# A change to a kernel

A Trainium2 kernel in raw Bass. Each change is traced through the code before it is run; then its result is given, and at the end why.

## The inputs

From the reference program:

~~~python
D_MODEL = 1024
BATCH = 1
SEQ = 1024
DEPTH = 2
DEC_BATCH = 1
DEC_SEQ = 32
PAST_LEN = 512
CHUNK = 64
QBLOCK = 128
N_A = DEPTH // 2
N_B = DEPTH - N_A
H_A = 8
DK_A = D_MODEL // (2 * H_A)
DV_A = D_MODEL // H_A
QK_A = H_A * DK_A
V_A = H_A * DV_A
IN_A = 2 * QK_A + 2 * V_A + 2 * H_A
H_B = 8
HD_B = D_MODEL // (2 * H_B)
K_B = H_B * 2 * HD_B
V_B = H_B * 2 * HD_B
Q_B = H_B * 2 * HD_B
D_FF = 4 * D_MODEL
EPS = 1e-6
NEG_INF = -1e30
kernel_name = 'yoco_mlstm_diffattn_stream_step'
_drawn_inputs = setup_inputs
def setup_inputs(seed: int = 0) -> dict:
    key = jax.random.key(seed)
    ks = jax.random.split(key, 32)
    def nrm(k, shape, scale):
        return jax.random.normal(k, shape, jnp.float32) * scale
    return {
        'x_prompt': nrm(ks[0], (BATCH, SEQ, D_MODEL), 1.0),
        'x_sample': nrm(ks[1], (DEC_BATCH, DEC_SEQ, D_MODEL), 1.0),
        'cache_k': nrm(ks[2], (DEC_BATCH, PAST_LEN, H_B, 2, HD_B), 1.0),
        'cache_v': nrm(ks[3], (DEC_BATCH, PAST_LEN, H_B, 2 * HD_B), 1.0),
        'state_c': nrm(ks[4], (N_A, DEC_BATCH, H_A, DK_A, DV_A), 0.5),
        'state_n': nrm(ks[5], (N_A, DEC_BATCH, H_A, DK_A), 0.5),
        'state_m': nrm(ks[6], (N_A, DEC_BATCH, H_A), 1.0),
        'w_in_a': nrm(ks[7], (N_A, D_MODEL, IN_A), D_MODEL ** -0.5),
        'b_i_a': nrm(ks[8], (N_A, H_A), 0.1),
        'b_f_a': 3.0 + nrm(ks[9], (N_A, H_A), 0.5),
        'g_h_a': 1.0 + nrm(ks[10], (N_A, V_A), 0.02),
        'w_out_a': nrm(ks[11], (N_A, V_A, D_MODEL), V_A ** -0.5),
        'g_kv': 1.0 + nrm(ks[12], (D_MODEL,), 0.02),
        'w_kv': nrm(ks[13], (D_MODEL, K_B + V_B), D_MODEL ** -0.5),
        'w_q_b': nrm(ks[14], (N_B, D_MODEL, Q_B), D_MODEL ** -0.5),
        'lambda_q1': nrm(ks[15], (N_B, HD_B), 0.1),
        'lambda_k1': nrm(ks[16], (N_B, HD_B), 0.1),
        'lambda_q2': nrm(ks[17], (N_B, HD_B), 0.1),
        'lambda_k2': nrm(ks[18], (N_B, HD_B), 0.1),
        'g_sub_b': 1.0 + nrm(ks[19], (N_B, V_B), 0.02),
        'w_o_b': nrm(ks[20], (N_B, V_B, D_MODEL), V_B ** -0.5),
        'g_mix_pre': 1.0 + nrm(ks[21], (DEPTH, D_MODEL), 0.02),
        'g_mix_post': 1.0 + nrm(ks[22], (DEPTH, D_MODEL), 0.02),
        'g_ffn_pre': 1.0 + nrm(ks[23], (DEPTH, D_MODEL), 0.02),
        'g_ffn_post': 1.0 + nrm(ks[24], (DEPTH, D_MODEL), 0.02),
        'w_up': nrm(ks[25], (DEPTH, D_MODEL, D_FF), D_MODEL ** -0.5),
        'w_down': nrm(ks[26], (DEPTH, D_FF, D_MODEL), D_FF ** -0.5),
    }
def setup_inputs(seed=0):
    import zlib
    import numpy as np
    out = dict(_drawn_inputs(seed))
    spreads = {}
    factors = {'g_h_a': 3.607,
     'g_kv': 2.857,
     'lambda_k2': 3.9,
     'g_sub_b': 5.544,
     'g_mix_post': 2.903,
     'g_ffn_pre': 3.21,
     'g_ffn_post': 3.373}
    for name, (base, spread) in spreads.items():
        noise = np.random.default_rng([zlib.crc32(name.encode()), seed]).standard_normal(out[name].shape)
        drawn = base * np.exp(spread * noise) if base else spread * noise
        out[name] = __import__('jax').numpy.asarray(drawn.astype(out[name].dtype))
    for name, factor in factors.items():
        out[name] = (out[name] * factor).astype(out[name].dtype)
    return out
~~~

## The kernel

This version passes the check below. Parts that the changes do not touch are left out, as marked.

~~~python
from contextlib import ExitStack
import math
import concourse.bass as bass
from concourse import mybir
F32 = mybir.dt.float32
F32R = mybir.dt.float32r
ALU = mybir.AluOpType
ACT = mybir.ActivationFunctionType
AX = mybir.AxisListType.X
P = 128
D = 1024
KB = D // P
SEQ, DEC = 1024, 32
T = SEQ + DEC
NG = 3
G = T // NG
# ... lines 17 to 21 left out
NCH = NT + 1
NPAIR = H // 2
DFF = 4 * D
FFG = DFF // 512
# ... lines 26 to 42 left out
G_KV = G_MLP0 + 36 * FFG
G_Q = G_KV + NG * N_KV
# ... lines 45 to 50 left out
def stream_step(nc, x_prompt, x_sample, cache_k, cache_v, state_c, state_n, state_m, w_in, b_i, b_f, g_h, w_out,
# ... lines 52 to 54 left out
    with ExitStack() as ctx:
# ... lines 56 to 68 left out
        RB = sb("RB", [P, T])
# ... lines 70 to 101 left out
        with ExitStack() as sc:
# ... lines 103 to 110 left out
            MT = sb("MT", [P, 2, G], F32, sc)
            M2 = sb("M2", [P, 2, G], F32, sc)
# ... lines 113 to 137 left out
        PS = ctx.enter_context(nc.psum_tensor("PS", [P, 8, 512], F32))
        def gcol(name, k):
            j = GAINS.index(name) * KB
            return GN[:, j + k:j + k + 1] if isinstance(k, int) else GN[:, bass.ds(k + j, 1)]
        def grp(g):
            return slice(g * G, (g + 1) * G)
        def spare(e, mlp):
            if mlp:
                c = slice(2 * G, 2 * G + 256)
                return XH[:, 4 * e:4 * e + 4, c], XL[:, 4 * e:4 * e + 4, c]
            c = slice(e * G, e * G + 256)
# ... lines 149 to 151 left out
        def kv_stage(n):
            return STG[:, n % 4, :] if n % 4 < 2 else STG2[:, n % 4 - 2, :]
# ... lines 154 to 217 left out
                return AS[self.f, self.slot, c:c + w]
            def total(self, m):
                return SM[self.f, self.hp, m, self.i:self.i + 1]
            def first_map(self):
                return P0[self.f, self.third, 0:self.keys]
            def second_map(self):
                return P1[self.f, self.par, 0:self.keys]
        FILL = (2, 3, 4, 5, 6, 7)
        TAKE = (4, 6, 8)
        OUT_ROUND = (6, 7, 8)
        ATT_SET = 8
        PH = {n: i + 1 for i, n in enumerate(PHASES)}
# ... lines 230 to 239 stand in the diff
            def __init__(self, name):
                self.b, self.mlp = BOUNDS[name], name in MLP_BOUND
                if self.mlp:
                    self.order = [(o, g) for g in range(NG) for o in range(KB)]
                else:
                    self.order = [(o, g) for o in range(4) for g in range(NG)]
                    self.order += [(o, g) for g in range(NG) for o in range(4, KB)]
                self.first = 0 if self.mlp else 12
                self.per = 8 if self.mlp else 4
            def adds(self, i):
                return 21 * self.b + sum(o > 0 for o, g in self.order[:i + 1])
            def whole(self, g):
                return self.adds(self.order.index((KB - 1, g)))
            def reuse(self, i):
                o, g = self.order[i]
# ... lines 255 to 260 stand in the diff
                return range(self.steps(23)[-1] + 1, 24)
            def at(self, n):
                return self.first + (n if self.mlp else n // 2)
        @block.sync
        def _(sp):
            gains_in, consts = sem("gains_in"), sem("consts")
            for j, (w, r) in enumerate([(g_mix_pre, 0), (g_mix_post, 16), (g_ffn_pre, 32), (g_ffn_post, 48)]):
                sp.dma_start(gain_rows[r:r + 16, :], w.rearrange("l (k p) -> (l k) p", p=P)).then_inc(gains_in, 16)
            sp.dma_start(gain_rows[64:72, :], g_kv.rearrange("(k p) -> k p", p=P)).then_inc(gains_in, 16)
            sp.dma_start(gain_rows[72:80, :], g_h.rearrange("l (k p) -> (l k) p", p=P)).then_inc(gains_in, 16)
            sp.dma_start(gain_rows[80:88, :], g_sub.rearrange("l (k p) -> (l k) p", p=P)).then_inc(gains_in, 16)
            x_t = x_prompt[0].rearrange("(t p) n -> t p n", p=P)
            for j in range(4):
# ... lines 274 to 322 left out
            order = [Chunk(n // 2, n % 2) for n in range(NCH)]
            for n in range(NT):
                unit_weights(19 + n)
                chunk_loads(order[n], order[n + 1], order[n + 2] if n + 2 < NCH else None)
# ... lines 327 to 343 left out
        def _(pe):
            mm_done, bank_free, w_lo = sem("mm_done"), sem("bank_free"), sem("w_lo")
# ... lines 346 to 349 left out
            def unit(s, w_count, g0, behind=None):
                pe.wait_ge(w_lo, w_count)
                for g in range(NG):
                    bank = PS[:, 3 * s + g, 0:G]
                    pe.wait_ge(bank_free, g0 + (g + 1))
                    for k in range(KB):
                        ws = slice(k * P, k * P + P)
                        mm = three(bank, WH[:, s, ws], WL[:, s, ws], XH[:, k, grp(g)], XL[:, k, grp(g)],
                                   k == 0, k == KB - 1)
                    mm.then_inc(mm_done, 1)
# ... lines 360 to 365 left out
            def first_pair(u0, g0, split, n=2, behind=None):
                pe.wait_ge(w_lo, u0 + n)
                pe.wait_ge(bank_free, g0 + 3 * n)
                for k in range(KB):
                    pe.wait_ge(sem("x_lo"), KB * SPLITS[split] + k + 1)
                    ws = slice(k * P, k * P + P)
                    for s in range(n):
                        for g in range(NG):
                            mm = three(PS[:, 3 * s + g, 0:G], WH[:, s, ws], WL[:, s, ws], XH[:, k, grp(g)],
                                       XL[:, k, grp(g)], k == 0, k == KB - 1)
                            if k == KB - 1:
                                mm.then_inc(mm_done, 1)
                    if behind is not None:
                        behind(k)
            def sums(name, what, total, count):
                pe.wait_ge(sem(total), count)
                for c, t0, L in pieces(int(what[1])):
                    mm = pe.matmul(PS[0:L, 7, c:c + 1], SQ[:, t0:t0 + L], ones[:, :], start=True, stop=True)
                mm.then_inc(sem("tok_sum"), 1)
            def spread(name, what):
                n = stat(name, what)
                pe.wait_ge(sem("tok_pow"), n + 1)
                pe.wait_ge(sem("rb"), 3 + n)
                for p, (c, t0, L) in enumerate(pieces(int(what[1]))):
                    mm = pe.matmul(PS[:, 6, p * P:p * P + L], TV[0:L, 2, c:c + 1].to_broadcast([L, P]), ident[0:L, 0:L],
                                   start=True, stop=True)
                mm.then_inc(sem("tok_spread"), 1)
            def y_sums(name, g):
                it = Items(name)
                sums(name, f"y{g}", "yq_add", it.whole(g))
            def x_sums(name, g):
                sums(name, f"x{g}", "xq_add", 21 * BOUNDS[name] + 7 * g + 7)
            def along(name, half_item):
                for n, g in ((20, 0), (36, 1)):
                    if half_item == n:
# ... lines 401 to 407 stand in the diff
                        spread(name, "x0")
            def spread_first():
                pe.wait_ge(sem("n0_pow"), 1)
                for t in range(NCH):
                    L = P if t < NT else DEC
                    if t == NT:
                        pe.wait_ge(sem("rb"), 1)
                    mm = pe.matmul(PS[:, 6 + t // 4 % 2, (t % 4) * P:(t % 4) * P + L],
                                   TV[0:L, 2, t:t + 1].to_broadcast([L, P]), ident[0:L, 0:L], start=True, stop=True)
                    if t % 4 == 3 or t == NT:
                        mm.then_inc(sem("n0_spread"), 1)
            barrier(pe, PH["load"])
            pe.wait_ge(sem("gains_in"), 16 * 7)
# ... lines 421 to 438 left out
            for g in range(NG):
                pe.wait_ge(sem("x_lo0"), -(-(g + 1) * G // P))
                for k in range(KB):
                    mm = three(PS[0:40, 5 - g, 0:G], WGH[:, k, :], WGL[:, k, :], XH[:, k, grp(g)], XL[:, k, grp(g)],
# ... lines 443 to 506 left out
            def fill(C, g):
                s = (C.par + 1) % 2
                pe.wait_ge(w_lo, C.n + (FILL0 + 1))
                pe.wait_ge(bank_free, 3 * C.n + (RING + 3 * FILL0 + g))
                for k in range(KB):
                    ws = slice(k * P, k * P + P)
                    mm = three(PS[:, 7, 0:G], WH[:, s, ws], WL[:, s, ws], XH[:, k, grp(g)], XL[:, k, grp(g)],
                               k == 0, k == KB - 1)
                mm.then_inc(mm_done, 1)
# ... lines 516 to 528 left out
            pe.wait_ge(bank_free, RING + 3 * FILL0)
# ... lines 530 to 540 left out
            def out_last(name, u0, g0):
                for u in (2, 3):
                    unit(u % 2, u0 + u + 1, g0 + 3 * u)
                for g in range(NG):
                    for u in range(4, KB):
# ... lines 546 to 548 left out
                        pe.wait_ge(bank_free, g0 + 12 + t + 1)
                        for k in range(KB):
# ... lines 551 to 554 left out
                            mm = three(PS[:, t % 6, 0:G], wh, wl, XH[:, k, grp(g)], XL[:, k, grp(g)], k == 0, k == KB - 1)
                            if k == 3:
                                along(name, 4 * t + 2)
                        mm.then_inc(mm_done, 1)
                        along(name, 4 * t + 4)
            first_pair(U_OUT, G_OUT, "h")
            out_last("b0", U_OUT, G_OUT)
            def boundary(name, u0, g0):
                b, nu = BOUNDS[name], UNITS_AT[name]
                for g in range(NG):
                    for s in range(nu):
                        if g == 0:
                            pe.wait_ge(w_lo, u0 + s + 1)
                        pe.wait_ge(bank_free, g0 + nu * g + s + 1)
                        for k in range(KB):
                            if s == 0:
                                pe.wait_ge(sem("bx_lo"), 24 * b + 8 * g + k + 1)
                            ws = slice(k * P, k * P + P)
                            wh, wl = (WH[:, s, ws], WL[:, s, ws]) if s < 2 else spare_block(s - 2 if name == "b1" else s, k)
                            mm = three(PS[:, (nu * g + s) % 6, 0:G], wh, wl, XH[:, k, grp(g)], XL[:, k, grp(g)],
                                       k == 0, k == KB - 1)
                            if (g, s, k) == (0, 0, 5):
# ... lines 577 to 585 stand in the diff
                    if g == 0:
                        x_sums(name, 2)
                    if g == 1:
                        spread(name, "x2")
                if name == "b1":
                    unit(0, u0 + 5, g0 + 12, last_stat)
                else:
                    unit(1, u0 + 4, g0 + 9, last_stat)
            def mlp(l, u0, g0):
                def group(j, first=False):
                    for m in range(4 if first else 0, 4):
                        unit(m % 2, 8 * j + (u0 + m + 1), 36 * j + (g0 + 3 * m))
                    for d in range(4):
                        s = d % 2
                        pe.wait_ge(w_lo, 8 * j + (u0 + 5 + d))
                        for b in range(2):
                            for g in range(NG):
                                pe.wait_ge(bank_free, 36 * j + (g0 + 12 + 6 * d + 3 * b + g + 1))
                                for k in range(4):
# ... lines 605 to 608 left out
                                    mm = three(PS[:, 3 * b + g, 0:G], WH[:, s, ws], WL[:, s, ws],
                                               HH[:, k, grp(g)], HL[:, k, grp(g)], k == 0, k == 3)
                                mm.then_inc(mm_done, 1)
# ... lines 612 to 614 left out
                j, name = FFG - 1, ("b1", "b3")[l]
                for m in range(4):
                    unit(m % 2, 8 * j + (u0 + m + 1), 36 * j + (g0 + 3 * m))
                for g in range(NG):
                    for d in range(4):
                        for b in range(2):
# ... lines 621 to 623 left out
                            pe.wait_ge(bank_free, 36 * j + (g0 + 12 + i + 1))
                            for k in range(4):
# ... lines 626 to 632 left out
                                mm = three(PS[:, i % 6, 0:G], wh, wl, HH[:, k, grp(g)], HL[:, k, grp(g)], k == 0, k == 3)
                            mm.then_inc(mm_done, 1)
                            along(name, 2 * i + 2)
            boundary("b0", U_MLP0, G_MLP0)
            mlp(0, U_MLP0, G_MLP0)
            boundary("b1", U_KV, G_KV)
            def row_op(q):
                v, r = q // 3, q % 3
                pe.wait_ge(bank_free, RING + G_KV + (9 + v if v < 4 else 3 * v + 3))
                pe.wait_ge(sem("kv_rows"), max(q - 1, 0))
                if r == 2:
                    mm = pe.transpose(PS[0:DEC, 6 + q % 2, 0:P], kv_stage(v)[:, SEQ:T], ident[:, :])
                else:
                    for t in range(4):
                        c = (4 * r + t) * P
                        mm = pe.transpose(PS[:, 6 + q % 2, t * P:t * P + P], kv_stage(v)[:, c:c + P], ident[:, :])
# ... lines 649 to 654 left out
            for n in range(5, N_KV - 1):
                unit(n % 2, U_KV + n + 1, G_KV + 3 * n, rows_behind(n))
            n = N_KV - 1
            pe.wait_ge(w_lo, U_KV + n + 1)
            pe.wait_ge(bank_free, G_KV + 3 * n + 3)
            for k in range(KB):
                ws = slice(k * P, k * P + P)
                for g in range(NG):
                    mm = three(PS[:, 3 + g, 0:G], WH[:, 1, ws], WL[:, 1, ws], XH[:, k, grp(g)], XL[:, k, grp(g)],
                               k == 0, k == KB - 1)
                    if k == KB - 1:
                        mm.then_inc(mm_done, 1)
# ... lines 667 to 675 left out
            def att_scores(t, first):
# ... lines 677 to 679 left out
                if t.i == 0:
                    pe.wait_ge(bank_free, 3 * t.h + (RING + G_Q + 3))
# ... lines 682 to 732 left out
            def att_fill(q, t):
                s = (t.hp + 1) % 2
                i0 = 12 * FILL.index(t.i)
# ... lines 736 to 740 left out
                if i0 % 24 == 0:
                    pe.wait_ge(bank_free, 6 * q + (RING + unit0 + g))
                for k in range((i0 % 24) // 3, (i0 % 24) // 3 + 4):
                    ws = slice(k * P, k * P + P)
                    mm = three(PS[:, 7, 0:G], WH[:, s, ws], WL[:, s, ws], XH[:, k, grp(g)], XL[:, k, grp(g)],
                               k == 0, k == KB - 1)
                if i0 % 24 == 12:
                    mm.then_inc(mm_done, 1)
            def att_cache(q, t):
                pe.wait_ge(sem("ck_in"), 32 * q + (16 * t.hp + 16))
                pe.wait_ge(bank_free, 6 * q + (RING + G_Q + 3 * (t.hp + 1)))
# ... lines 752 to 754 left out
            def att_turn_of_loop(q, first=False, last=False):
                for m in range(TPT + (3 if last else 0)):
# ... lines 757 to 761 left out
                    if m < TPT and t.i in OUT_ROUND and not (first and t.hp == 0):
                        att_out(t.h - 1, 1 - t.hp, OUT_ROUND.index(t.i), t.n - 3)
# ... lines 764 to 767 left out
                    if not (first and m < 3):
                        o = Tile(q, m - 3)
                        if m < TPT and t.i in OUT_ROUND and not (first and t.hp == 0):
                            pe.wait_ge(sem("a_otc"), 3 * t.h + (OUT_ROUND.index(t.i) - 2))
# ... lines 772 to 781 left out
            out_last("b2", U_WO, G_WO)
            boundary("b2", U_MLP1, G_MLP1)
            mlp(1, U_MLP1, G_MLP1)
            def out_rows(t):
                L = P if t < NT else DEC
                pe.wait_ge(sem("x_new"), 72 + 8 * (-(-(t * P + L) // G)))
                if t < 3:
                    pe.wait_ge(bank_free, RING + G_MLP1 + 36 * FFG)
# ... lines 790 to 799 left out
            y_sums("b3", 2)
            out_rows(2)
            spread("b3", "y2")
# ... lines 803 to 805 left out
        def _(act):
            mm_done, bank_free, w_hi = sem("mm_done"), sem("bank_free"), sem("w_hi")
            def split_hi(s, u2, g):
                act.wait_ge(sem(f"w_in{s}"), 16 * u2 + 16)
                if g is not None:
                    act.wait_ge(mm_done, g)
                act.activation(WH[:, s, :], WR[:, s, :], ACT.Copy).then_inc(w_hi, 1)
            def split_spare(e, u2, g, mlp):
                act.wait_ge(sem(f"w_in{e % 2}"), 16 * u2 + 16)
                act.wait_ge(mm_done, g)
                act.activation(spare(e, mlp)[0], raw_in(e % 2), ACT.Copy).then_inc(w_hi, 1)
            def take_first():
                for b, c in enumerate((slice(0, 512), slice(512, SEQ), slice(SEQ, T))):
                    act.wait_ge(sem("n0_spread"), b + 1)
                    act.activation(RB[:, c], PS[:, 6 + b % 2, 0:c.stop - c.start], ACT.Copy).then_inc(sem("rb"), 1)
            def take_rms(name, what):
                act.wait_ge(sem("tok_spread"), stat(name, what) + 1)
                act.activation(RB[:, grp(int(what[1]))], PS[:, 6, 0:G], ACT.Copy).then_inc(sem("rb"), 1)
            def square(it, i, freed):
                o, g = it.order[i]
                ps = PS[:, i % 6, 0:G]
                if it.mlp:
                    act.wait_ge(bank_free, freed + i + 1)
                else:
                    act.wait_ge(mm_done, freed - RING + i + 1)
                if it.reuse(i) is not None:
                    act.wait_ge(sem("yq_add"), it.reuse(i))
                act.activation(SQ[:, grp(g)] if o == 0 else STG[:, o % 2, grp(g)], Y[:, o, grp(g)] if it.mlp else ps,
                               ACT.Square).then_inc(sem("squared"), 1)
                if not it.mlp:
                    act.activation(Y[:, o, grp(g)], ps, ACT.Copy).then_inc(bank_free, 1)
            def x_step(name, j, pre):
                b, g, k = BOUNDS[name], j // KB, j % KB
                act.wait_ge(sem("x_new"), 24 * b + j + 1)
                act.activation(XH[:, k, grp(g)], X[:, k, grp(g)], ACT.Copy, scale=gcol(pre, k)).then_inc(sem("bx_hi"), 1)
                if k >= 3:
                    act.wait_ge(sem("xq_add"), 21 * b + 7 * g + k - 2)
                act.activation(SQ[:, grp(g)] if k == 0 else STG[:, k % 2, grp(g)], X[:, k, grp(g)], ACT.Square)\
                    .then_inc(sem("squared_x"), 1)
            def last_pass(name, pre, freed, u0, done):
                it = Items(name)
# ... lines 847 to 853 stand in the diff
                    if pre and i == it.at(18):
                        split_hi(0, u0 // 2, done[0])
# ... lines 856 to 870 stand in the diff
            act.activation(GN[:, :], PS[:, 7, 0:88], ACT.Copy).then_inc(sem("gains"), 1)
            def weights_hi():
                split_hi(0, 0, None)
                act.wait_ge(sem("wg_in"), 16)
                act.wait_ge(sem("wg_zero"), 2)
                act.activation(WGH[:, :, 0:8], WG[:, :, 0:8], ACT.Copy).then_inc(sem("wg_hi"), 1)
                act.activation(WGH[:, :, 32:40], WG[:, :, 8:16], ACT.Copy).then_inc(sem("wg_hi"), 1)
            def tile(t):
                return (slice(t * P, t * P + P), P) if t < NT else (slice(SEQ, T), DEC)
            def x_tile(t):
                c, L = tile(t)
                act.wait_ge(sem(f"x_in{t % 4}"), 16 * (t // 4) + 16)
                if t:
# ... lines 884 to 903 left out
            def stored_unit(i, s, n3, dst):
                act.wait_ge(bank_free, n3 + (RING + 3))
# ... lines 906 to 1027 left out
            def out_dense(name, g0, u0, pre, u1, g1):
# ... lines 1029 to 1037 left out
                last_pass(name, pre, RING + g0, u1, (g0 + 21, g0 + 22))
            act.wait_ge(sem("st_out"), 128)
            act.wait_ge(sem("m_st"), 32)
            out_dense("b0", G_OUT, U_OUT, "ffn_pre0", U_MLP0, G_MLP0)
            def mlp(l, u0, g0):
                def half(j, n, m, g):
                    act.wait_ge(bank_free, RING + 36 * j + (g0 + n + 1))
                    act.activation(HH[:, m, grp(g)], MT[:, n % 2, :], ACT.Square).then_inc(sem("h_hi"), 1)
                def up(j, first=False):
                    if first:
                        for n in range(9):
                            if n == 6:
                                split_hi(1, u0 // 2 + 1, g0 + 8)
                                take_rms(("b0", "b2")[l], "x2")
# ... lines 1052 to 1069 left out
                last_pass(("b1", "b3")[l], ("kv", None)[l], RING + g1, (U_KV, None)[l], (g1 + 18, g1 + 20))
            mlp(0, U_MLP0, G_MLP0)
# ... lines 1072 to 1090 left out
            def keys_out(n):
                act.wait_ge(bank_free, RING + G_KV + (9 + n if n < 4 else 3 * n + 3))
                store(n % 4, kT_s[n], kv_stage(n), "kt_st")
            def queries_in(k):
                act.wait_ge(sem("kv_last"), k + 1) if k < KB - 1 else act.wait_ge(mm_done, G_KV + 3 * N_KV)
# ... lines 1096 to 1107 left out
            split_hi(0, U_KV // 2 + 2, G_KV + 9)
            split_hi(1, U_KV // 2 + 2, G_KV + 10)
            take_rms("b1", "x2")
            for n in range(4):
                keys_out(n)
            for n in range(4, N_KV - 1):
# ... lines 1114 to 1117 left out
                split_hi(n % 2, (U_KV + n) // 2 + 1, G_KV + 3 * n + 3)
# ... lines 1119 to 1132 left out
            split_hi(1, (U_KV + N_KV) // 2, G_KV + 3 * N_KV)
# ... lines 1134 to 1192 left out
            def att_turn_of_loop(q, first=False, last=False):
                for m in range(TPT + (2 if last else 0)):
# ... lines 1195 to 1198 left out
                    if out:
                        if t.i == OUT_ROUND[0]:
                            act.wait_ge(sem("o_st"), 16 * (t.h - 1))
                        att_out(t.h - 1, OUT_ROUND.index(t.i), OTS)
# ... lines 1203 to 1221 left out
            out_dense("b2", G_WO, U_WO, "ffn_pre1", U_MLP1, G_MLP1)
            mlp(1, U_MLP1, G_MLP1)
# ... lines 1224 to 1230 left out
            take_rms("b3", "y2")
# ... lines 1232 to 1234 left out
        def _(dve):
            mm_done, bank_free, w_hi, w_lo = sem("mm_done"), sem("bank_free"), sem("w_hi"), sem("w_lo")
# ... lines 1237 to 1239 left out
            def split_spare(e, u1, mlp):
                dve.wait_ge(w_hi, u1)
                hi, lo = spare(e, mlp)
                dve.tensor_tensor(lo, raw_in(e % 2), hi.bitcast(F32), ALU.subtract).then_inc(w_lo, 1)
            def token_var(name, what):
                n, g = stat(name, what), int(what[1])
                dve.wait_ge(sem("tok_sum"), n + 1)
                dve.tensor_scalar(TV[:, 1, 3 * g:3 * g + 2], PS[:, 7, 3 * g:3 * g + 2], EPS, None, ALU.add)
                dve.tensor_scalar(TV[0:G - 2 * P, 1, 3 * g + 2:3 * g + 3], PS[0:G - 2 * P, 7, 3 * g + 2:3 * g + 3], EPS, None,
                                  ALU.add).then_inc(sem("tok_var"), 1)
            def rms_ready(name, what):
                dve.wait_ge(sem("rb"), 3 + stat(name, what) + 1)
            def step_lo(name, j, pre):
                g, k = j // KB, j % KB
                dve.wait_ge(sem("bx_hi"), 24 * BOUNDS[name] + j + 1)
                dve.scalar_tensor_tensor(XL[:, k, grp(g)], X[:, k, grp(g)], gcol(pre, k), XH[:, k, grp(g)].bitcast(F32),
                                         ALU.mult, ALU.subtract).then_inc(sem("bx_lo"), 1)
            def x_step(name, j, post, pre):
                g, k, n = j // KB, j % KB, 24 * BOUNDS[name] + j + 1
                if k == 0:
                    rms_ready(name, f"y{g}")
                for b in range(0 if k == 0 else k + 1, min(k + 2, KB)):
                    dve.tensor_tensor(Y[:, b, grp(g)], Y[:, b, grp(g)], RB[:, grp(g)], ALU.mult).then_inc(sem("y_scaled"), 1)
                dve.wait_ge(sem("y_scaled"), n)
                dve.scalar_tensor_tensor(X[:, k, grp(g)], Y[:, k, grp(g)], gcol(post, k), X[:, k, grp(g)], ALU.mult, ALU.add)\
                    .then_inc(sem("x_new"), 1)
                if pre and j:
                    step_lo(name, j - 1, pre)
            def add_square(it, i):
                o, g = it.order[i]
                if o:
                    dve.wait_ge(sem("squared"), 24 * it.b + i + 1)
                    dve.wait_ge(sem("yq_add"), it.adds(i) - 1)
                    dve.tensor_tensor(SQ[:, grp(g)], SQ[:, grp(g)], STG[:, o % 2, grp(g)], ALU.add)\
                        .then_inc(sem("yq_add"), 1)
            def add_x(it, j):
                g, k = j // KB, j % KB
                if k:
                    dve.wait_ge(sem("squared_x"), 24 * it.b + j + 1)
# ... lines 1279 to 1284 stand in the diff
                    add_square(it, it.first - 1)
                for i in range(it.first, 24):
                    o, g = it.order[i]
                    if it.mlp:
                        dve.wait_ge(mm_done, done + i + 1)
                        y = Y[:, o, grp(g)]
                        dve.tensor_tensor(y, y, PS[:, i % 6, 0:G], ALU.add).then_inc(bank_free, 1)
# ... lines 1292 to 1298 stand in the diff
                        if pre and j:
                            add_x(it, j - 1)
                    if pre and i == it.at(19 if it.mlp else 20):
                        split_lo(0, u0 + 1)
                    if pre and i == it.at(21):
# ... lines 1304 to 1320 stand in the diff
            def x_lo(k, gain, name):
                dve.wait_ge(sem("x_hi"), KB * SPLITS[name] + k + 1)
                if gain is None:
                    dve.tensor_tensor(XL[:, k, :], Y[:, k, :], XH[:, k, :].bitcast(F32), ALU.subtract)\
                        .then_inc(sem("x_lo"), 1)
                    return
                src = X[:, k, :] if name != "wo" else STG[:, k % 2, :] if k < KB - 2 else OTS if k < KB - 1 else OTL
                dve.scalar_tensor_tensor(XL[:, k, :], src, gcol(gain, k), XH[:, k, :].bitcast(F32),
                                         ALU.mult, ALU.subtract).then_inc(sem("x_lo"), 1)
            dve.memset(TV[:, :, :], 1.0)
            dve.memset(half[:, :], -0.5)
            dve.memset(mean_eps[:, 0:1], 1.0 / P)
            dve.memset(mean_eps[:, 1:2], EPS)
            dve.memset(ones[:, :], 1.0 / D)
            dve.sem_inc(bank_free, RING)
# ... lines 1336 to 1338 left out
            dve.tensor_scalar(GN[:, 80:88], GN[:, 80:88], 1.0 - LAM_INIT, None, ALU.mult)
# ... lines 1340 to 1346 left out
            def x_tile(t):
# ... lines 1348 to 1353 left out
                g0 = GAINS.index("mix_pre0") * KB
                dve.tensor_tensor(XG[:, t % 2, :, 0:L], X[:, :, c], GN[:, g0:g0 + KB].unsqueeze(2).to_broadcast([P, KB, L]),
                                  ALU.mult).then_inc(sem("x_scaled"), 1)
# ... lines 1357 to 1369 left out
            dve.tensor_scalar(TV[:, 1, :], TV[:, 0, :], 1.0 / D, EPS, ALU.mult, ALU.add).then_inc(sem("n0_var"), 1)
# ... lines 1371 to 1376 left out
            ln(dve.tensor_tensor(lam_in[:, 0, :], lam_in[:, 0, :], lam_in[:, 1, :], ALU.mult))
            ln(dve.tensor_tensor(lam_in[:, 2, :], lam_in[:, 2, :], lam_in[:, 3, :], ALU.mult))
# ... lines 1379 to 1382 left out
            for g in range(NG):
                dve.wait_ge(sem("gates_mm"), g + 1)
                dve.tensor_tensor(rows[0:H, R_LI, grp(g)], PS[0:H, 5 - g, 0:G], RB[0:H, grp(g)], ALU.mult)\
                    .then_inc(sem("gates_read"), 1)
                dve.tensor_tensor(rows[0:H, R_LF, grp(g)], PS[32:40, 5 - g, 0:G], RB[0:H, grp(g)], ALU.mult)\
                    .then_inc(sem("gates_read"), 1)
            def take(s, g, n):
                dve.wait_ge(mm_done, n)
                dve.tensor_tensor(STG[:, s, grp(g)], PS[:, 3 * s + g, 0:G], RB[:, grp(g)], ALU.mult)\
                    .then_inc(bank_free, 1)
# ... lines 1393 to 1409 left out
            gl(dve.tensor_scalar(gg, lf, -1.0, None, ALU.mult))
# ... lines 1411 to 1417 left out
            gl(dve.tensor_tensor_scan(fc, RST[:, :], lf, 0.0, ALU.mult, ALU.add))
# ... lines 1419 to 1446 left out
            def inter(C):
# ... lines 1448 to 1451 left out
                dve.tensor_tensor(QI[:, :, C.f], CH[:, C.par, 0:4, C.f], QI[:, :, C.f], ALU.mult).then_inc(sem("c_qi"), 1)
# ... lines 1453 to 1458 left out
            def weighted(C):
                dve.wait_ge(sem("c_scores"), C.n + 1)
                dve.wait_ge(sem("c_dt"), 8 * C.n + 8)
                for a in range(2):
                    dve.scalar_tensor_tensor(SD[C.f, a:H:2, C.f], PS[C.f, 3 + a, 0:4 * C.L].rearrange("p (h t) -> p h t", h=4),
                                             K_SCALE, DT[C.f, a:H:2, C.f], ALU.mult, ALU.mult).then_inc(sem("c_sd"), 1)
                dve.wait_ge(sem("c_kn"), C.n + 1)
                k3 = KN[C.f, :].rearrange("p (h d) -> p h d", h=H)
                dve.tensor_tensor(k3, k3, DT[C.f, :, C.L - 1:C.L].to_broadcast([C.L, H, DK]), ALU.mult)\
# ... lines 1468 to 1471 left out
            def denominator(C):
                dve.wait_ge(sem("c_qn"), 4 * C.n + 8)
                cl(C, 1, dve.scalar_tensor_tensor(C.number(4), C.number(2), -1.0, C.number(2), ALU.mult, ALU.max))
                cl(C, 2, dve.tensor_tensor(C.number(4), C.number(4), C.number(1), ALU.max))
                cl(C, 3, dve.reciprocal(C.number(3), C.number(4)))
            def update(C):
                S = C.state
                dve.wait_ge(sem("c_kv"), C.n + 1)
                for p in range(NPAIR):
                    new = PS[:, 3 + p // 3, (p % 3) * (DV + 1):(p % 3 + 1) * (DV + 1)]
                    dve.scalar_tensor_tensor(S[:, p, :], S[:, p, :], DEC4[:, p:p + 1], new, ALU.mult, ALU.add)\
                        .then_inc(sem("c_upd"), 1)
            def variance(C):
                dve.wait_ge(sem("c_sn"), C.n + 1)
                cl(C, 4, dve.reduce_sum(C.number(4), SN[C.f, :, :], AX))
                cl(C, 5, dve.tensor_tensor(C.number(5), C.number(3), C.number(3), ALU.mult))
                cl(C, 6, dve.tensor_tensor(C.number(5), C.number(5), C.number(4), ALU.mult))
                cl(C, 7, dve.tensor_scalar(C.number(5), C.number(5), 1.0 / DV, EPS, ALU.mult, ALU.add))
            def normed(C):
                dve.wait_ge(sem("c_pow"), C.n + 1)
                cl(C, 8, dve.tensor_tensor(C.number(7), C.number(6), C.number(3), ALU.mult))
                dve.tensor_tensor(HN[C.f, :, :], HN[C.f, :, :], C.number(7).unsqueeze(2).to_broadcast([C.L, H, DV]),
                                  ALU.mult).then_inc(sem("c_hs"), 1)
# ... lines 1495 to 1498 left out
            def take_o(C, g):
# ... lines 1500 to 1502 left out
                dve.wait_ge(mm_done, 3 * C.n + (3 * FILL0 + g + 1))
                dve.tensor_tensor(STG[:, s, grp(g)], PS[:, 7, 0:G], RB[:, grp(g)], ALU.mult).then_inc(bank_free, 1)
# ... lines 1505 to 1537 left out
            for k in range(KB):
# ... lines 1539 to 1541 left out
                dve.scalar_tensor_tensor(Y[:, k, :], Y[:, k, :], gcol("h", k), OG[:, k % 4, :], ALU.mult, ALU.mult)\
# ... lines 1543 to 1546 left out
            def out_dense(name, u0, g0, post, pre, u1):
# ... lines 1548 to 1557 left out
                last_pass(name, post, pre, g0, u1)
            out_dense("b0", U_OUT, G_OUT, "mix_post0", "ffn_pre0", U_MLP0)
            def mlp(l, u0, g0):
                def spot(n, first):
                    return (n % 3, n // 3, n % 6) if first and n < 9 else (n // 3, n % 3, n % 6)
                def low(j, n, first=False):
# ... lines 1564 to 1566 left out
                    dve.tensor_tensor(HL[:, m, grp(g)], M2[:, n % 2, :], HH[:, m, grp(g)].bitcast(F32), ALU.subtract)\
                        .then_inc(sem("h_lo"), 1)
                def up(j, first=False):
                    name = ("b0", "b2")[l]
                    for n in range(12):
# ... lines 1572 to 1574 left out
                        if first and n == 6:
                            split_lo(1, u0 + 4)
                            token_var(name, "x2")
                        if first and n < 9 and m == 0:
                            rms_ready(name, f"x{g}")
                        dve.wait_ge(mm_done, 36 * j + (g0 + n + 1))
                        dve.scalar_tensor_tensor(MT[:, n % 2, :], PS[:, bank, 0:G], 0.0, RB[:, grp(g)], ALU.max, ALU.mult)\
                            .then_inc(bank_free, 1)
# ... lines 1583 to 1585 left out
                def group(j, first=False):
                    up(j, first)
                    for d in range(4):
                        split_lo((d + 1) % 2, 8 * j + (u0 + d + 6))
                        for b in range(2):
                            for g in range(NG):
                                n = 12 + 6 * d + 3 * b + g
                                dve.wait_ge(mm_done, 36 * j + (g0 + n + 1))
                                y = Y[:, 2 * d + b, grp(g)]
                                if first:
                                    dve.tensor_copy(y, PS[:, 3 * b + g, 0:G]).then_inc(bank_free, 1)
                                else:
                                    dve.tensor_tensor(y, y, PS[:, 3 * b + g, 0:G], ALU.add).then_inc(bank_free, 1)
                group(0, first=True)
                with dve.Fori(1, FFG - 1) as j:
                    group(j)
                j = FFG - 1
                up(j)
                split_lo(1, 8 * j + (u0 + 6))
                for e in range(2):
# ... lines 1606 to 1621 stand in the diff
                    dve.wait_ge(sem(f"kt_st{n % 4}"), 16 * (n // 4))
                for g in range(NG):
                    if g == 2 and ahead:
                        split_lo(n % 2, U_KV + n + 3)
                    dve.wait_ge(mm_done, G_KV + 3 * n + g + 1)
                    dve.tensor_tensor(kv_stage(n)[:, grp(g)], PS[:, 3 * (n % 2) + g, 0:G], RB[:, grp(g)], ALU.mult)\
                        .then_inc(bank_free, 1)
            for n in range(4, N_KV - 1):
                kv_unit(n)
            for k in range(KB):
                x_lo(k, "mix_pre1", "n2")
            kv_unit(N_KV - 1, False)
            split_lo(1, U_KV + N_KV + 2)
# ... lines 1635 to 1637 left out
            def take_q(g, n, s, bank):
                dve.wait_ge(mm_done, n)
                dve.scalar_tensor_tensor(QQ[:, s, grp(g)], PS[:, bank, 0:G], ATT_SCALE, RB[:, grp(g)],
                                         ALU.mult, ALU.mult).then_inc(bank_free, 1)
# ... lines 1642 to 1656 left out
            def att_share(t):
# ... lines 1658 to 1660 left out
                dve.scalar_tensor_tensor(t.number(3), t.total(0), t.number(2), lam[t.f, 5:6], ALU.mult, ALU.mult)\
                    .then_inc(sem("a_c"), 1)
            def att_combine(t):
                dve.wait_ge(sem("a_c"), t.n + 1)
                dve.scalar_tensor_tensor(t.first_map(), t.second_map(), t.number(3), t.first_map(), ALU.mult, ALU.add)\
                    .then_inc(sem("a_comb"), 1)
            def att_variance(h, hp):
                s0 = SM[:, hp, 0, :]
                dve.scalar_tensor_tensor(HS[:, 1, :], s0, EPS, s0, ALU.mult, ALU.mult)
# ... lines 1670 to 1672 left out
                dve.scalar_tensor_tensor(HS[:, 2, :], HS[:, 0, :], 1.0 / P, HS[:, 1, :], ALU.mult, ALU.add)\
                    .then_inc(sem("a_var"), 1)
            def att_norm(h, hp):
                dve.wait_ge(sem("a_pow"), h + 1)
                dve.tensor_tensor(OC[:, hp, :, :], OC[:, hp, :, :], HS[:, 3, :].unsqueeze(2).to_broadcast([P, NCH, P]),
                                  ALU.mult).then_inc(sem("a_on"), 1)
# ... lines 1679 to 1681 left out
            def att_turn_of_loop(q, first=False, last=False):
                for m in range(TPT + (4 if last else 0)):
# ... lines 1684 to 1686 left out
                    if m < TPT:
                        if t.i in TAKE and not (last and t.hp == 1):
                            g = TAKE.index(t.i)
# ... lines 1690 to 1708 left out
            out_dense("b2", U_WO, G_WO, "mix_post1", "ffn_pre1", U_MLP1)
            mlp(1, U_MLP1, G_MLP1)
# ... lines 1711 to 1714 left out
        def _(pool):
            def token_pow(name, what):
                n, g = stat(name, what), int(what[1])
# ... lines 1718 to 1729 left out
            barrier(pool, PH["load"])
            pool.wait_ge(sem("n0_var"), 1)
            pool.tensor_tensor(TV[:, 2, :], TV[:, 1, :], half[:, :], ALU.pow).then_inc(sem("n0_pow"), 1)
            pool.wait_ge(sem("gates_read"), 6)
            pool.memset(mask[:, :], 0.0).then_inc(sem("sel"), 1)
            pool.wait_ge(sem("sel"), 1)
            pool.affine_select(out=mask[:, :], in_=mask[:, :], compare_op=ALU.is_ge, fill=NEG, base=0,
                               pattern=[[1, LC]], channel_multiplier=-1).then_inc(sem("sel"), 1)
            def chunk_pow(C):
                pool.wait_ge(sem("c_den"), 8 * C.n + 7)
                pool.tensor_tensor(C.number(6), C.number(5), half[C.f, 0:H], ALU.pow).then_inc(sem("c_pow"), 1)
            with pool.Fori(0, NT // 2) as i:
                for m in range(2):
# ... lines 1743 to 1749 stand in the diff
                def group(j, first=False):
                    for n in range(12):
                        if first and n == 6:
                            token_pow(("b0", "b2")[l], "x2")
                        pool.wait_ge(sem("bank_free"), RING + 36 * j + (g0 + n + 1))
                        pool.tensor_tensor(M2[:, n % 2, :], MT[:, n % 2, :], MT[:, n % 2, :], ALU.mult)\
                            .then_inc(sem("h_sq"), 1)
                group(0, True)
                with pool.Fori(1, FFG) as j:
                    group(j)
            boundary("b0")
            mlp(0, G_MLP0)
            boundary("b1")
# ... lines 1763 to 1785 left out
            boundary("b2")
            mlp(1, G_MLP1)
            boundary("b3", False)
# ... lines 1789 to 1812 left out
~~~

## The check

Each version is built for the chip and then run in the instruction-level simulator with its race detector on. The run must end, and the outputs must be finite and agree with the reference within bounds. A version can fail by a data race, a semaphore race, a deadlock, NaN or inf, wrong values, a read of memory that it has not written, or a refusal by the build. The simulator fills memory that was never written with NaN and refuses most reads of bytes that still belong to an earlier tile.

## Change 1, to the kernel above

~~~diff
--- before.py
+++ after.py
@@ -230,10 +230,12 @@
         SPLITS = {n: i for i, n in enumerate(["h", "n2", "wo"])}
         BOUNDS = {n: i for i, n in enumerate(["b0", "b1", "b2", "b3"])}
         MLP_BOUND = ("b1", "b3")
+        STATS = {"b0": ("y0", "y1", "x0", "y2", "x1", "x2"), "b1": ("y0", "y1", "y2", "x0", "x1", "x2"),
+                 "b3": ("y0", "y1", "y2")}
+        STATS["b2"] = STATS["b0"]
         UNITS_AT = {"b0": 3, "b1": 4, "b2": 3}
         def stat(name, what):
-            order = ("y0", "y1", "x0", "y2", "x1", "x2") if name != "b3" else ("y0", "y1", "y2")
-            return 6 * BOUNDS[name] + order.index(what)
+            return 6 * BOUNDS[name] + STATS[name].index(what)
         def pieces(g):
             return [(3 * g + p, g * G + p * P, min(P, G - p * P)) for p in range(3)]
         class Items:
@@ -255,6 +257,8 @@
                 return self.adds(self.order.index((o - 2, g))) if o > 2 else None
             def steps(self, i):
                 i -= self.first
+                if self.b == BOUNDS["b1"]:
+                    return [(i - 11) // 2] if i >= 11 and i % 2 else []
                 js = [i - 11] if self.mlp else [2 * i - 10, 2 * i - 9]
                 return [j for j in js if j >= 0]
             def rest(self):
@@ -401,7 +405,7 @@
                         y_sums(name, g)
                     if half_item == n + 2:
                         spread(name, f"y{g}")
-                if name != "b3":
+                if name in ("b0", "b2"):
                     if half_item == 44:
                         x_sums(name, 0)
                     if half_item == 46:
@@ -577,9 +581,14 @@
                                 y_sums(name, 2)
                             if (g, s, k) == (0, 1, 1):
                                 spread(name, "y2")
-                            if (g, s, k) == (1, 0, 5):
+                            if name == "b1":
+                                if (g, s, k) == (0, 2, 1):
+                                    x_sums(name, 0)
+                                if (g, s, k) == (0, 2, 5):
+                                    spread(name, "x0")
+                            if (g, s, k) == ((1, 1, 5) if name == "b1" else (1, 0, 5)):
                                 x_sums(name, 1)
-                            if (g, s, k) == (1, 1, 2):
+                            if (g, s, k) == ((1, 2, 2) if name == "b1" else (1, 1, 2)):
                                 spread(name, "x1")
                         mm.then_inc(mm_done, 1)
                 def last_stat(g):
@@ -847,7 +856,7 @@
                 for i in range(it.first, 24):
                     square(it, i, freed)
                     for n, what in ((10, "y0"), (18, "y1"), (22, "x0")):
-                        if i == it.at(n) and (pre or what != "x0"):
+                        if i == it.at(n) and (not it.mlp or what != "x0"):
                             take_rms(name, what)
                     for j in it.steps(i) if pre else ():
                         x_step(name, j, pre)
@@ -856,15 +865,14 @@
                     if pre and i == it.at(20):
                         split_hi(1, u0 // 2, done[1])
                 for j in it.rest() if pre else ():
-                    if j == 16:
-                        take_rms(name, "y2")
-                    if j == 15:
+                    if j == (8 if it.mlp else 15):
                         split_spare(0 if it.mlp else 2, u0 // 2 + 1, 0, False)
-                    if j == 18 and it.mlp:
+                    if j == 10 and it.mlp:
                         split_spare(1, u0 // 2 + 1, 0, False)
+                    for n, what in ((10, "y2"), (13, "x0"), (20, "x1")) if it.mlp else ((16, "y2"), (21, "x1")):
+                        if j == n:
+                            take_rms(name, what)
                     x_step(name, j, pre)
-                    if j == 20:
-                        take_rms(name, "x1")
             act.sem_inc(sem("x_cp_a"), 2)
             barrier(act, PH["load"])
             act.wait_ge(sem("gains_turned"), 1)
@@ -1279,6 +1287,12 @@
                     dve.wait_ge(sem("xq_add"), 21 * it.b + 7 * g + k - 1)
                     dve.tensor_tensor(SQ[:, grp(g)], SQ[:, grp(g)], STG[:, k % 2, grp(g)], ALU.add)\
                         .then_inc(sem("xq_add"), 1)
+            def first_take(n):
+                s, g = n % 4, n // 4
+                if s == 0:
+                    rms_ready("b1", f"x{g}")
+                dve.wait_ge(mm_done, G_KV + n + 1)
+                dve.tensor_tensor(kv_stage(s)[:, grp(g)], PS[:, n % 6, 0:G], RB[:, grp(g)], ALU.mult).then_inc(bank_free, 1)
             def last_pass(name, post, pre, done, u0):
                 it = Items(name)
                 if not it.mlp:
@@ -1292,7 +1306,7 @@
                     if i > it.first:
                         add_square(it, i - 1)
                     for n, what in ((9, "y0"), (17, "y1"), (21, "x0")):
-                        if i == it.at(n) and (pre or what != "x0"):
+                        if i == it.at(n) and (not it.mlp or what != "x0"):
                             token_var(name, what)
                     for j in it.steps(i):
                         x_step(name, j, post, pre)
@@ -1304,17 +1318,18 @@
                         split_lo(1, u0 + 2)
                 add_square(it, 23)
                 for j in it.rest():
-                    if pre and j == 16:
+                    if pre and j == (9 if it.mlp else 16):
                         split_spare(0 if it.mlp else 2, u0 + 3, False)
-                    if pre and j == 19 and it.mlp:
+                    if pre and j == 11 and it.mlp:
                         split_spare(1, u0 + 4, False)
                     x_step(name, j, post, pre)
                     if pre:
                         add_x(it, j - 1)
-                    if j == 14:
-                        token_var(name, "y2")
-                    if pre and j == 20:
-                        token_var(name, "x1")
+                    for n, what in ((8, "y2"), (11, "x0"), (18, "x1")) if pre and it.mlp else ((14, "y2"), (20, "x1")):
+                        if j == n and (pre or what == "y2"):
+                            token_var(name, what)
+                    if name == "b1" and j in (14, 16, 18, 20):
+                        first_take(j // 2 - 7)
                 if pre:
                     step_lo(name, 23, pre)
                     add_x(it, 23)
@@ -1606,16 +1621,12 @@
                     split_spare(e, 8 * j + (u0 + 7 + e), True)
                 last_pass(("b1", "b3")[l], ("ffn_post0", "ffn_post1")[l], ("kv", None)[l], 36 * j + g0 + 12, (U_KV, None)[l])
             mlp(0, U_MLP0, G_MLP0)
-            for n in range(12):
-                s, g = n % 4, n // 4
+            for n in range(4, 12):
                 if n == 8:
                     split_lo(0, U_KV + 5)
                     split_lo(1, U_KV + 6)
                     token_var("b1", "x2")
-                if s == 0:
-                    rms_ready("b1", f"x{g}")
-                dve.wait_ge(mm_done, G_KV + n + 1)
-                dve.tensor_tensor(kv_stage(s)[:, grp(g)], PS[:, n % 6, 0:G], RB[:, grp(g)], ALU.mult).then_inc(bank_free, 1)
+                first_take(n)
             def kv_unit(n, ahead=True):
                 dve.wait_ge(sem("kv_turned"), 3 * (n - 3))
                 if n < H + 4:
@@ -1743,7 +1754,7 @@
                     chunk_pow(Chunk(i, m))
             chunk_pow(Chunk(NT // 2, 0))
             def boundary(name, pre=True):
-                for what in ("y0", "y1", "x0", "y2", "x1", "x2") if pre else ("y0", "y1", "y2"):
+                for what in STATS[name]:
                     if what != "x2" or name == "b1":
                         token_pow(name, what)
             def mlp(l, g0):
~~~

### Trace

1. The hunks in order:
- `STATS`: stat order becomes a table. b1 is now y0,y1,y2,x0,x1,x2; b0, b2 and b3 keep theirs. It feeds `tok_*` and `rb` counts.
- `steps`: b1 runs one x step at each odd i from 11.
- `along`: b1 loses its x0 sum and spread there.
- `boundary` (PE): b1 gains x0 sum at (0,2,1) and spread at (0,2,5). x1 moves to (1,1,5) and (1,2,2). Banks 7 and 6.
- ACT `last_pass`: x0 in the main loop only for non-mlp. In the rest, spare splits are at j=8 and 10, takes at 10, 13 and 20.
- DVE `first_take`: new helper on `kv_stage`, `RB`, `bank_free`.
- DVE `last_pass`: spare splits at 9 and 11, `token_var` at 8, 11 and 18, first takes at 14, 16, 18 and 20.
- DVE after mlp(0): the take loop starts at 4.
- Pool: iterates `STATS[name]`.

2. Do the boundaries other than b1 keep their schedule? b0/b2: `first` is 12, steps(23) gives 12 and 13, rest is 14..23. DVE keeps y2 at 14 and x1 at 20. ACT takes y2 before 16; x1 "before x_step 21" equals the old "after x_step 20". The main-loop x0 guard is `not it.mlp`, true as before. b3: rest is 13..23, `pre` is None, so only y2 at 14 survives. Its ACT rest is empty. They are unchanged.

3. b1 steps: i=11→j0, 13→1, 15→2, 17→3, 19→4, 21→5, 23→6; `rest` is 7..23. All 24 j occur once on both engines.

4. Does the main loop block? DVE at i=11 needs `rb` for y0, which ACT takes at i=10 after DVE's `token_var` at i=9. ACT j=3 (i=17) needs one xq_add: add_x(1), issued by DVE at i=15, which needs ACT x_step 1 at i=13. ACT j=6 (i=23) needs add_x(4), issued at DVE i=21. ACT j=7 needs add_x(5), at DVE i=23. Each need lies earlier on the other engine.

5. y2. PE reaches `y_sums(name, 2)` at (0,0,5), needing bx_lo 24+6. step_lo(5) runs in DVE x_step 6. yq_add is complete after `add_square(it, 23)`. DVE's `token_var` y2 at j=8 can therefore finish. PE's k=7 needs step_lo(7), inside x_step 8. Spread y2 at (0,1,1) needs w_lo u0+2 (DVE i=21), tok_pow, and `rb` through y1 (ACT i=18). ACT takes y2 at j=10.

6. Spare weights. Could ACT at j=8 overwrite a block the last mlp matmuls still read, given `mm_done` wait 0? The body of `spare(e, False)` is left out in part. However, ACT's square at i=23 has waited `freed + 24` on `bank_free`, and DVE raised that only after the 24th `mm_done`. Every mlp matmul has completed whichever buffer it is. ACT reaches j=8 on x_new from DVE x_step 7, with weights loading once `split_lo(0)` at i=19 frees the raw slot; the SP lines are left out. DVE at j=9 waits w_hi u0+3, given at ACT j=8. At j=11 it waits u0+4, given at ACT j=10. No circle.

7. x0. `x_sums(name, 0)` at (0,2,1) needs xq_add 21+7, i.e. add_x(7), issued at DVE j=8. The unit needs w_lo u0+3, from j=9. DVE's `token_var` x0 at j=11 comes after both. Before it, add_x(10) needs ACT x_step 10, which follows the y2 take; that take's own wait goes back to DVE j=8. Spread x0 at (0,2,5) needs `rb` ≥ 3+9, which is y2 taken. ACT takes x0 before x_step 13. DVE first needs x_step 13 at its j=14.

8. x1. Sum at (1,1,5), item 5: needs bx_lo 24+16 and xq_add 21+14, both from DVE j=16. Item 5's bank needs no first take if RING is 6, as the six-bank ring suggests. DVE waits at j=18. Spread at (1,2,2) is item 6, bank 0, needing first_take(0), done at j=14. ACT takes x1 before x_step 20, first needed by DVE's add_x(20) at j=21. This advances too.

9. First takes: j=14,16,18,20 give n=0,1,2,3, all g=0. n=0 waits x0's `rb`, given at ACT j=13. The `mm_done` counts G_KV+1..+4 need items (0,0)..(0,3); the last needs w_lo u0+4, from j=11. Then n runs 4..11 after the pass: each n once. At n=8 the splits wait on ACT's `split_hi` after G_KV+9 and +10. Items 8 and 9 need takes 2 and 3 at most. x2's sum follows a unit needing take 6, already made.

10. Are the stage bytes free? `kv_stage(0)` and `(1)` are `STG[:, 0/1, grp(0)]`. ACT's later squares write groups 1 and 2 only, because j≥8 from there. Group 0's last square, j=7, was consumed by add_x(7) at DVE j=8, after `squared_x`. `kv_stage(2)` and `(3)` lie in STG2, whose allocation is left out; nothing printed between the old and new place uses it. The possible Y view would have group 0 consumed by j=7.

11. RB: x0 overwrites `RB[:, grp(0)]`. Its last reader is the scaling of Y block 7, in x_step 6. The take comes behind x0's sum, behind xq_add 28, behind that scaling. x1 over y1 is ordered alike: group 1's scaling ends at j=14.

12. SQ: ACT j=8 rewrites `SQ[:, grp(1)]` while PE might read y1's sum. x_new 33 follows `rms_ready` y1, which follows that matmul. At j=16 the same holds through y2. x0's sum reads group 0, not rewritten in this boundary.

13. PSUM banks 6 and 7. Here a collision would need two engines in one bank without an order between them. PE order in b1 is sum, spread, sum, spread for y2, x0, x1, then x2. Each spread waits tok_pow, which follows DVE's read of bank 7, so the next sum finds bank 7 quiet. Each spread also waits for ACT's previous read of bank 6. Item banks 0..5 stay guarded by `bank_free` and `mm_done`. PE does not write bank 0 again before take 0. The Trainium skill's PSUM page asks for this per-bank guarding.

14. Counts: ACT takes y0(10), y1(18), y2, x0, x1, then x2; DVE and Pool use the same order, matching the b1 row. `tok_var` order is 9, 17, then 8, 11, 18 of the rest, then x2. The new operands repeat legal forms from the moved code, and the closures see `STATS` in the enclosing scope.

15. Weighing: no cycle, miscount or unordered access was found. The riskiest new access is `first_take` writing STG during the x squares. It is closed by `dve.wait_ge(sem("squared_x"), ...)` in add_x(7) and by the disjoint `grp(g)` columns. Residual risk lies in the unseen STG2 allocation and SP load waits. The forecast is a pass.

Verdict before the run: it passes the check (chance of passing: 86 in 100).

### Result

The version passed the check. It also gave the right result on a Trainium2 chip.

## Why change 1 passed

A near version deadlocked:

~~~text
DeadlockException: Deadlock detected!
simulate(): machine quiescent with 34 timeline(s) still parked — deadlock:
  core 0 I-11680: parked on SemWait { wait: SyncWait { sync_type: semaphore, id: 156, ant_name: Some("tok_spread"), wait_mode: sem_ge_imm, wait_value: Some(11), wait_reg: None }, receive_overhead_ns: 8 }
  core 0 I-15022: parked on SemWait { wait: SyncWait { sync_type: semaphore, id: 213, ant_name: Some("bx_hi"), wait_mode: sem_ge_imm, wait_value: Some(45), wait_reg: None }, receive_overhead_ns: 7 }
[cut]
~~~

From that version to this one:

~~~diff
--- before.py
+++ after.py
@@ -1288,4 +1288,10 @@
                     dve.tensor_tensor(SQ[:, grp(g)], SQ[:, grp(g)], STG[:, k % 2, grp(g)], ALU.add)\
                         .then_inc(sem("xq_add"), 1)
+            def first_take(n):
+                s, g = n % 4, n // 4
+                if s == 0:
+                    rms_ready("b1", f"x{g}")
+                dve.wait_ge(mm_done, G_KV + n + 1)
+                dve.tensor_tensor(kv_stage(s)[:, grp(g)], PS[:, n % 6, 0:G], RB[:, grp(g)], ALU.mult).then_inc(bank_free, 1)
             def last_pass(name, post, pre, done, u0):
                 it = Items(name)
@@ -1323,4 +1329,6 @@
                         if j == n and (pre or what == "y2"):
                             token_var(name, what)
+                    if name == "b1" and j in (14, 16, 18, 20):
+                        first_take(j // 2 - 7)
                 if pre:
                     step_lo(name, 23, pre)
@@ -1614,14 +1622,10 @@
                 last_pass(("b1", "b3")[l], ("ffn_post0", "ffn_post1")[l], ("kv", None)[l], 36 * j + g0 + 12, (U_KV, None)[l])
             mlp(0, U_MLP0, G_MLP0)
-            for n in range(12):
-                s, g = n % 4, n // 4
+            for n in range(4, 12):
                 if n == 8:
                     split_lo(0, U_KV + 5)
                     split_lo(1, U_KV + 6)
                     token_var("b1", "x2")
-                if s == 0:
-                    rms_ready("b1", f"x{g}")
-                dve.wait_ge(mm_done, G_KV + n + 1)
-                dve.tensor_tensor(kv_stage(s)[:, grp(g)], PS[:, n % 6, 0:G], RB[:, grp(g)], ALU.mult).then_inc(bank_free, 1)
+                first_take(n)
             def kv_unit(n, ahead=True):
                 dve.wait_ge(sem("kv_turned"), 3 * (n - 3))
~~~

The new x1 spread is the tight place. PE issues `spread(name, "x1")` at (1, 2, 2), inside item 4+2 = 6, whose bank is 6 % 6 = 0. Item 6 must first pass `pe.wait_ge(bank_free, g0 + nu * g + s + 1)`. With a six-bank ring (RING's value is not printed), that needs take 0.

The line that keeps it right is `if name == "b1" and j in (14, 16, 18, 20):` with `first_take(j // 2 - 7)`. Take 0 comes at j=14.

The near version made every take after `last_pass`, which closes a circle:
- PE waits in item 6 for take 0.
- ACT waits in `take_rms` for the x1 spread. The stat is 6 + 4 = 10, so it waits for `tok_spread` 11, as printed.
- DVE's x_step 21 calls `step_lo(name, 20)`, which waits for `bx_hi` 24 + 20 + 1 = 45, as printed. ACT issues that increment only behind the x1 take.
- DVE therefore never leaves `last_pass` to make take 0.

PE's own wait is not in the printed part of the message, so that link is likely, from the code. The rule comes from the code: each engine's waits block its later instructions, and a bank is reused only after its take.

The trace in hindsight. The forecast was right. Step 8 decided it: item 6, bank 0, first_take(0) at j=14. It did not spell out that this take breaks a circle.

Step 8 is false in one detail: "first needed by DVE's add_x(20) at j=21". The first need is `step_lo(name, 20)` inside x_step 21, ahead of add_x(20); the near run parks there, at `bx_hi` 45.

Step 8 inferred RING. Step 6 leaned on the left-out SP loads and the partly printed `spare`. Step 10 guessed about STG2 and a Y view. The pass settles these doubts for the simulator, and the chip run gave the right result.

To carry over. When a statistic's matmul moves into a later work item of a PSUM ring, check which take frees that item's bank, and that the taking engine reaches it before its first wait that depends on the statistic.
